# A change to a kernel

A Trainium2 kernel in raw Bass. Each change is traced through the code before it is run; then its result is given, and at the end why.

## The inputs

From the reference program:

~~~python
D_MODEL = 1024
BATCH = 1
SEQ = 512
DEPTH = 2
CHUNK = 64
Q_BLOCK = 128
N_MIXERS = 2
N_CONV_LAYERS = (DEPTH + 1) // 2
N_ATTN_LAYERS = DEPTH // 2
CONV_WIDTH = 31
N_HEADS = 8
HEAD_DIM = D_MODEL // N_HEADS // 2
V_DIM = 2 * HEAD_DIM
N_GROUPS = 4
EXPERTS_PER_GROUP = 8
N_EXPERTS = N_GROUPS * EXPERTS_PER_GROUP
TOP_K = 2
D_EXPERT = D_MODEL // 2
ROW_BLOCK = 256
EPS = 1e-6
kernel_name = "hybrid_conv_diffattn_hmoe"
_drawn_inputs = setup_inputs
def setup_inputs(seed: int = 0) -> dict:
    key = jax.random.key(seed)
    ks = iter(jax.random.split(key, 32))
    f32 = jnp.float32
    def nrm(shape, scale):
        return jax.random.normal(next(ks), shape, f32) * scale
    def gain(shape):
        return 1.0 + nrm(shape, 0.02)
    D, NC, NA = D_MODEL, N_CONV_LAYERS, N_ATTN_LAYERS
    return {
        "x": nrm((BATCH, SEQ, D), 1.0),
        "norm1_g": gain((DEPTH, D)),
        "norm2_g": gain((DEPTH, D)),
        "conv_w_in": nrm((NC, D, 2 * D), D ** -0.5),
        "conv_b_in": nrm((NC, 2 * D), 0.02),
        "conv_dw": nrm((NC, CONV_WIDTH, D), CONV_WIDTH ** -0.5),
        "conv_dw_b": nrm((NC, D), 0.02),
        "conv_ln_g": gain((NC, D)),
        "conv_ln_b": nrm((NC, D), 0.02),
        "conv_w_out": nrm((NC, D, D), D ** -0.5),
        "conv_b_out": nrm((NC, D), 0.02),
        "attn_w_qkv": nrm((NA, D, 3 * D), D ** -0.5),
        "attn_q_g": gain((NA, HEAD_DIM)),
        "attn_k_g": gain((NA, HEAD_DIM)),
        "attn_lq1": nrm((NA, HEAD_DIM), 0.1),
        "attn_lk1": nrm((NA, HEAD_DIM), 0.1),
        "attn_lq2": nrm((NA, HEAD_DIM), 0.1),
        "attn_lk2": nrm((NA, HEAD_DIM), 0.1),
        "attn_subln_g": gain((NA, V_DIM)),
        "attn_w_o": nrm((NA, D, D), D ** -0.5),
        "moe_w_grp": nrm((DEPTH, D, N_GROUPS), D ** -0.5),
        "moe_b_grp": nrm((DEPTH, N_GROUPS), 0.01),
        "moe_w_exp": nrm((DEPTH, D, N_EXPERTS), D ** -0.5),
        "moe_b_exp": nrm((DEPTH, N_EXPERTS), 0.01),
        "moe_w1": nrm((DEPTH, N_EXPERTS, D, D_EXPERT), D ** -0.5),
        "moe_w3": nrm((DEPTH, N_EXPERTS, D, D_EXPERT), D ** -0.5),
        "moe_w2": nrm((DEPTH, N_EXPERTS, D_EXPERT, D), D_EXPERT ** -0.5),
    }
def setup_inputs(seed=0):
    import zlib
    import numpy as np
    out = dict(_drawn_inputs(seed))
    spreads = {}
    factors = {'attn_q_g': 4.045,
     'attn_k_g': 3.078,
     'attn_lq1': 5.234,
     'attn_subln_g': 2.832,
     'moe_b_grp': 8.0,
     'moe_b_exp': 3.95}
    for name, (base, spread) in spreads.items():
        noise = np.random.default_rng([zlib.crc32(name.encode()), seed]).standard_normal(out[name].shape)
        drawn = base * np.exp(spread * noise) if base else spread * noise
        out[name] = __import__('jax').numpy.asarray(drawn.astype(out[name].dtype))
    for name, factor in factors.items():
        out[name] = (out[name] * factor).astype(out[name].dtype)
    return out
~~~

## The kernel

This version passes the check below. Parts that the changes do not touch are left out, as marked.

~~~python
import math
from contextlib import ExitStack
import concourse.bass as bass
from concourse import mybir
F32 = mybir.dt.float32
F16 = mybir.dt.float16
BF16 = mybir.dt.bfloat16
I32 = mybir.dt.int32
ALU = mybir.AluOpType
ACT = mybir.ActivationFunctionType
AX = mybir.AxisListType
P = 128
D = 1024
T = 512
NT = T // P
NC = D // P
EPS = 1e-6
# ... lines 18 to 23 stand in the diff
GROUPS = 4
PER_GROUP = 8
EXPERTS = GROUPS * PER_GROUP
D_EXPERT = 512
ROUTES = GROUPS + EXPERTS
SLOTS = 64
ASSIGN = 2 * T
OVER = (ASSIGN - 1) // (SLOTS + 1)
TILES = EXPERTS + OVER
STEPS = T // SLOTS - 1
RING = 6
UNIT = 4096
# ... lines 36 to 38 left out
MIX_UNITS = (6, 8)
MOE_UNITS = 3 * EXPERTS - 4
FIRST = (0, MIX_UNITS[0] + MOE_UNITS)
ROUTE_LOADS = 16 * (12 + 4 * LAYERS)
LAMBDA_INIT = 0.8 - 0.6 * math.exp(-0.3 * 1)
def trunk(nc, x, norm1_g, norm2_g, conv_w_in, conv_b_in, conv_dw, conv_dw_b, conv_ln_g, conv_ln_b,
# ... lines 45 to 50 left out
    def sem(name):
        return ctx.enter_context(nc.semaphore(name))
    with ctx:
        x_res = sb("x_res", [P, NT, D])
        hT = sb("hT", [P, NC, T])
# ... lines 56 to 58 left out
        area3 = sb("area3", [P, UNIT])
        scratch = sb("scratch", [P, 5632])
        ident = sb("ident", [P, P])
        ones = sb("ones", [P, P])
# ... lines 63 to 80 left out
        chan = sb("chan", [P, NC, TAPS + 5])
# ... lines 82 to 92 left out
        banks2 = [ctx.enter_context(nc.psum_tensor(f"banks{2 * i}_{2 * i + 1}", [P, 2, 512], F32)) for i in range(4)]
        bank = [banks2[i // 2][:, i % 2, :] for i in range(8)]
        xn_dram = [nc.dram_tensor(f"xn_dram{l}", [2 * T, D // 2], F32, kind="Internal").ap() for l in range(LAYERS)]
        y_dram = [nc.dram_tensor(f"y_dram{l}", [2 * ASSIGN, D // 2], F32, kind="Internal").ap() for l in range(LAYERS)]
# ... lines 97 to 102 left out
        unit_loaded = [sem(f"unit_loaded{i}") for i in range(RING)]
        extra_loaded = [sem(f"extra_loaded{k}") for k in range(4)]
        dve_chain, dve_taps = sem("dve_chain"), sem("dve_taps")
        act_chain = sem("act_chain")
        pool_chain = sem("pool_chain")
        ssq_done, std_done, xn_done = sem("ssq_done"), sem("std_done"), sem("xn_done")
        rstd_done = sem("rstd_done")
        xt_ready, xt_taken = sem("xt_ready"), sem("xt_taken")
        x_done = sem("x_done")
# ... lines 112 to 117 stand in the diff
        xn_stored, logits_ready, exp_in, exp_done = sem("xn_stored"), sem("logits_ready"), sem("exp_in"), sem("exp_done")
        picks_done, ranks_ready, hot_done, lists_ready, lists_done = (
            sem("picks_done"), sem("ranks_ready"), sem("hot_done"), sem("lists_ready"), sem("lists_done"))
        lists2_ready, lists2_done, ctl_done = sem("lists2_ready"), sem("lists2_done"), sem("ctl_done")
        qk_ready, qk_sq, q_ss, k_ss, q_copied, q_root, k_root, q_rs_done, k_done = (
            sem("qk_ready"), sem("qk_sq"), sem("q_ss"), sem("k_ss"), sem("q_copied"), sem("q_root"), sem("k_root"),
            sem("q_rs_done"), sem("k_done"))
        v_ready, v_done = sem("v_ready"), sem("v_done")
        s_ready, m_done, p_done, a_done = sem("s_ready"), sem("m_done"), sem("p_done"), sem("a_done")
        aT_ready, aT_done, o_ready, o_done, o_sq = sem("aT_ready"), sem("aT_done"), sem("o_ready"), sem("o_done"), sem("o_sq")
        on_std, on_done, oT_ready, oT_done = sem("on_std"), sem("on_done"), sem("oT_ready"), sem("oT_done")
# ... lines 129 to 155 left out
        def w_chunks(n):
            return unit(n).rearrange("p (c n) -> p c n", c=NC)
        xn = area1[:].rearrange("p (t f) -> p t f", t=NT)
        sq_ct = area1[:].rearrange("p (c t) -> p c t", c=NC)
        uT = area2[:].rearrange("p (c t) -> p c t", c=NC)
        chan_rows = area3[0:TAPS + 5, 0:D]
        b_wide = area2[:, 0:D]
        PAD = TAPS - 1
        u_buf = [scratch[:, b * (T + PAD):(b + 1) * (T + PAD)] for b in range(2)]
        base = 2 * (T + PAD)
        sg = [scratch[:, base + b * T:base + (b + 1) * T] for b in range(2)]
# ... lines 167 to 175 stand in the diff
        h_sb = [scratch[0:SLOTS, 3072 + s * 512:3584 + s * 512] for s in range(2)]
        hidT = [scratch[:, 4096 + s * 256:4352 + s * 256].rearrange("p (j k) -> p j k", j=4) for s in range(2)]
        y_sb = [scratch[:, 4608 + s * 512:5120 + s * 512] for s in range(2)]
        extra_units = (area3[:], hT[:].rearrange("p c t -> p (c t)"), area1[:], area2[:])
        r2 = lambda a, n: scratch[:, 3264 + a:3264 + a + n]
        lg_g = r2(0, NT * GROUPS).rearrange("p (t g) -> p t g", t=NT)
        lg_e = r2(16, NT * EXPERTS)
        sel = r2(256, NT * EXPERTS).rearrange("p (t e) -> p t e", t=NT)
# ... lines 184 to 187 left out
        both = r2(768, 64).bitcast(F16).rearrange("p (t e) -> p t e", t=NT)
# ... lines 189 to 206 left out
        ring3 = [area3[:, b * T:(b + 1) * T] for b in range(8)]
# ... lines 208 to 211 left out
        qk_sqb = [area1[:, c * T:(c + 1) * T] for c in range(2)]
        k_rs = area1[:, 4 * T:5 * T]
        k_std = area1[:, 2 * T:3 * T]
# ... lines 215 to 220 left out
        qk_bank = [bank[2], bank[3]]
        q_ss_bank = bank[4][:, 0:2 * NT]
        k_ss_bank = bank[0]
        v_bank, aT_bank, o_bank = bank[5], bank[6], bank[7]
# ... lines 225 to 236 left out
        def mix_bank(l, k):
            return bank[k % 4 + 2 * l]
        logit_bank = (bank[5], bank[1])
# ... lines 240 to 247 left out
        def _(sp):
            def mix_unit(n, src):
                sp.dma_start(w_chunks(n), src).then_inc(unit_loaded[n % RING], 16)
            def load_unit(dst, src, done):
                sp.dma_start(dst, src).then_inc(done, 16)
            def moe_weights(l, freed, meanwhile):
                n0 = FIRST[l] + MIX_UNITS[l]
# ... lines 255 to 263 left out
                def to_ring(r, src, *free):
                    n = n0 + r
                    sp.wait_ge(*free)
                    load_unit(unit(n), src, unit_loaded[n % RING])
                def to_extra(k, src, *free):
                    sp.wait_ge(*free)
                    load_unit(extra_units[k], src, extra_loaded[k])
# ... lines 271 to 277 left out
                to_extra(0, w3_of(2), mix_ready, 8 * (l + 1))
# ... lines 279 to 296 left out
                def over_tile(j, freed=None):
                    e = sp.value_load(ctl[0:1, bass.ds(j + 1, 1)], min_val=0, max_val=EXPERTS - 1)
                    for k, w in enumerate((w1_of(e), w3_of(e), w2_of(e))):
                        if freed:
                            sp.wait_ge(*freed[k])
                        load_unit(unit(n0 + MOE_UNITS + 3 + k), w, over_w[l] if k < 2 else over_w2[l])
# ... lines 303 to 315 left out
            for lo, hi in ((0, 16), (16, TAPS)):
                sp.dma_start(chan_rows[lo:hi, :], conv_dw[0, lo:hi]).then_inc(params_loaded, 16)
            parts = lambda ap: ap.rearrange("r (a n) -> r a n", a=16)
            for r, vec in enumerate((conv_dw_b, conv_ln_g, conv_ln_b, conv_b_in[:, 0:D], conv_b_in[:, D:2 * D])):
                sp.dma_start(parts(chan_rows[TAPS + r:TAPS + r + 1, :]), parts(vec)).then_inc(params_loaded, 16)
            mix_unit(0, cols_dram(w_in, 0))
            mix_unit(1, cols_dram(w_in, D))
            loaded(sp, 1)
            sp.dma_start(b_wide, conv_b_out.to_broadcast([P, D])).then_inc(bias_loaded, 16)
            mix_unit(2, cols_dram(w_in, 512))
            mix_unit(3, cols_dram(w_in, D + 512))
# ... lines 327 to 330 left out
            for s, (lo, vec) in enumerate(((0, attn_q_g), (64, attn_q_g), (0, attn_k_g), (64, attn_k_g))):
                sp.dma_start(qk_g[lo:lo + 64, s // 2:s // 2 + 1], vec[0].rearrange("(p o) -> p o", o=1)).then_inc(route_loaded, 16)
            sp.dma_start(sub_g[:], attn_subln_g[0].rearrange("(p o) -> p o", o=1)).then_inc(route_loaded, 16)
            for s, vec in enumerate((attn_lq1, attn_lk1, attn_lq2, attn_lk2)):
                sp.dma_start(lam_in[:, s, :], vec.to_broadcast([P, HEAD_DIM])).then_inc(route_loaded, 16)
# ... lines 336 to 341 left out
            n0 = FIRST[1]
            w_qkv, w_o = attn_w_qkv[0], attn_w_o[0]
            qkv_cols = (0, D, 2 * D, 512, D + 512, 2 * D + 512)
            done = main[0]
            def qkv_unit(n):
                mix_unit(n0 + n, cols_dram(w_qkv, qkv_cols[n]))
# ... lines 348 to 354 left out
            moe_weights(0, [(glu_ready, 4)] * 2 + [(glu_ready, 8)] * 2 + [(mix_ready, 4), (mix_ready, 8)], first_qkv)
# ... lines 356 to 362 left out
            for n in range(2):
                mix_unit(n0 + 6 + n, rows_dram(w_o, n * 512))
            moe_weights(1, [(v_ready, 4), (qk_ready, 15), (qk_ready, 16), (v_ready, 8), (mix_ready, 12), (mix_ready, 16)],
# ... lines 366 to 371 left out
        def _(pool):
            g = nc.gpsimd
            linked = [0]
            def link(ins):
                linked[0] += 1
                ins.then_inc(pool_chain, 1)
                pool.wait_ge(pool_chain, linked[0])
            g.memset(eps[:], EPS).then_inc(eps_ready, 1)
            link(g.memset(ones[:], 1.0))
# ... lines 381 to 390 left out
            for b in range(2):
                link(g.memset(u_buf[b][:, 0:PAD], 0.0))
# ... lines 393 to 398 left out
            link(g.memset(ident[:], 0.0))
            link(g.affine_select(out=ident[:], in_=ident[:], compare_op=ALU.not_equal, fill=1.0, base=0,
                                 pattern=[[-1, P]], channel_multiplier=1))
            link(g.memset(ones16[:], 1.0))
            link(g.affine_select(out=before16[:], in_=ones16[:], compare_op=ALU.is_gt, fill=0.0, base=0,
                                 pattern=[[1, P]], channel_multiplier=-1))
            g.memset(step_count[:], 0.0).then_inc(consts_ready, 1)
            pool.wait_ge(bias_loaded, 16)
            for t in range(NT):
# ... lines 408 to 414 stand in the diff
                    if w > 1:
                        pool.wait_ge(tap_added, k - 1)
                    g.tensor_tensor(pacc[ct % 2], pacc[ct % 2], tap[(k - 1) % TAP_BUFS], ALU.add).then_inc(tap_added, 1)
            def moe_rows(l):
                m, o = main[l], over[l]
                def gather(s, e, wait_at):
                    g.tensor_copy(at_in[:, s:s + 1], rows_in[:, bass.ds(e, 1)]).then_inc(at_copied[l], 1)
                    pool.wait_ge(at_copied[l], wait_at)
                    alone(pool)
                    g.indirect_dma_start(out=xe[s], out_offset=None, in_=xn_dram[l][:, :],
                                         in_offset=bass.IndirectOffsetOnAxis(ap=at_in[:, s:s + 1], axis=0),
                                         bounds_check=2 * T - 1, oob_is_err=False).then_inc(xe_loaded[l][s], 16)
# ... lines 427 to 441 left out
                for s in range(2):
                    g.indirect_dma_start(out=xe[s], out_offset=None, in_=xn_dram[l][:, :],
                                         in_offset=bass.IndirectOffsetOnAxis(ap=rows_in[:, s:s + 1], axis=0),
                                         bounds_check=2 * T - 1, oob_is_err=False).then_inc(xe_loaded[l][s], 16)
# ... lines 446 to 456 left out
                def over_gather(j):
# ... lines 458 to 460 left out
                    g.indirect_dma_start(out=xe[0], out_offset=None, in_=xn_dram[l][:, :],
                                         in_offset=bass.IndirectOffsetOnAxis(ap=at_in[:, 0:1], axis=0),
                                         bounds_check=2 * T - 1, oob_is_err=False).then_inc(over_xe[l], 16)
# ... lines 464 to 491 left out
        def _(act):
            a = nc.scalar
            linked = [0]
            def link(ins):
                linked[0] += 1
                ins.then_inc(act_chain, 1)
                act.wait_ge(act_chain, linked[0])
            act.wait_ge(eps_ready, 1)
            link(a.activation(small_at(21), eps[:], ACT.Sqrt))
            def norm_stats(n, t):
# ... lines 502 to 506 left out
                a.activation(std[:, t:t + 1], ssq[:, t:t + 1], ACT.Sqrt, bias=eps[:], scale=1.0 / D).then_inc(std_done, 1)
            def normalise(n, t):
                act.wait_ge(rstd_done, 4 * n + t + 1)
                a.activation(xn[:, t, :].rearrange("p (h q j) -> p h q j", h=2, j=4),
                             x_res[:, t, :].rearrange("p (q h j) -> p h q j", h=2, j=4), ACT.Copy,
                             scale=rstd[:, t:t + 1]).then_inc(xn_done, 1)
            for t in range(NT):
                norm_stats(N_PRE[0], t)
                normalise(N_PRE[0], t)
            def squares(ct):
                act.wait_ge(conv_done, ct + 1)
                a.activation(sq_ct[:, ct, :], uT[:, ct, :], ACT.Square).then_inc(sq_done, 1)
            act.wait_ge(chan_taken, 1)
            def gate(ct):
# ... lines 521 to 528 stand in the diff
                for w in range(POOL_TAPS):
                    k = ct * (POOL_TAPS - 1) + w - 1
                    dst = pacc[ct % 2] if w == 0 else tap[k % TAP_BUFS]
# ... lines 532 to 542 stand in the diff
                act.wait_ge(ln_x, ct + 1)
                a.activation(uT[:, ct, :], uT[:, ct, :], ACT.Silu, bias=chan[:, ct, TAPS + 2:TAPS + 3],
                             scale=chan[:, ct, TAPS + 1:TAPS + 2]).then_inc(ln_done, 1)
            def route(l):
                n = N_MOE[l]
                for t in range(NT):
                    norm_stats(n, t)
                    normalise(n, t)
                    act.wait_ge(xn_done, 4 * n + t + 1)
# ... lines 552 to 557 left out
            def silu_of(sems, s, e1):
                act.wait_ge(sems["up_ready"], e1)
                a.activation(s_sb[s][SLOTS:P, :], bank[2 + s][0:SLOTS, :], ACT.Silu).then_inc(sems["silu_done"], 1)
            def take_y(sems, s, e1):
                act.wait_ge(sems["y_ready"], e1)
                a.activation(y_sb[s], bank[6 + s][:], ACT.Copy).then_inc(sems["y_taken"], 1)
# ... lines 564 to 600 left out
            def qk_square(h, c):
                act.wait_ge(qk_ready, 2 * h + c + 1)
                a.activation(qk_sqb[c], qk_bank[c][:], ACT.Square).then_inc(qk_sq, 1)
                if c == 0:
                    a.activation(qT[h % 2], qk_bank[0][:], ACT.Copy).then_inc(q_copied, 1)
            def take_v(h):
# ... lines 607 to 609 left out
                a.activation(vh[h % 2].rearrange("p b f -> p (b f)"), v_bank[:], ACT.Copy).then_inc(v_done, 1)
            def probabilities(i):
# ... lines 612 to 616 left out
                for c in range(2):
                    a.activation(p_sb[i % 3][:, c, 0:W], score[:, c, 0:W], ACT.Exp, bias=mx_scaled[:, i % 4, c:c + 1],
                                 scale=q_rs[h % 2][:, 2 * b + c:2 * b + c + 1],
# ... lines 620 to 627 left out
            def take_aT(i):
# ... lines 629 to 632 left out
                a.activation(aT[i % 2][:, 0:P * (b + 1)], aT_bank[:, 0:P * (b + 1)], ACT.Copy).then_inc(aT_done, 1)
            for h, g, e in attention_steps():
# ... lines 635 to 654 left out
                if e is not None:
                    act.wait_ge(o_sq, NT * (e + 1))
                    cols = slice(NT * e, NT * (e + 1))
                    a.activation(o_std[:, cols], o_ssq[:, cols], ACT.Sqrt, bias=eps[:], scale=1.0 / P).then_inc(on_std, 1)
                if h is not None:
                    act.wait_ge(q_ss, h + 1)
                    a.activation(q_std, q_ss_bank, ACT.Sqrt, bias=eps[:], scale=1.0 / HEAD_DIM).then_inc(q_root, 1)
                    act.wait_ge(k_ss, h + 1)
                    a.activation(k_std, k_ss_bank[:], ACT.Sqrt, bias=eps[:], scale=1.0 / HEAD_DIM).then_inc(k_root, 1)
# ... lines 664 to 667 left out
        def _(dve):
            v = nc.vector
            linked = [0]
            def link(ins):
                linked[0] += 1
                ins.then_inc(dve_chain, 1)
                dve.wait_ge(dve_chain, linked[0])
            def invert_rms(n, t):
                dve.wait_ge(std_done, 4 * n + t + 1)
                v.reciprocal(rstd[:, t:t + 1], std[:, t:t + 1]).then_inc(rstd_done, 1)
            def take_hT(n, t):
                for h in range(2):
                    dve.wait_ge(xt_ready, 8 * n + 2 * t + h + 1)
                    v.tensor_tensor(hT[:, 4 * h:4 * h + 4, t * P:(t + 1) * P],
                                    bank[6 + h][:].rearrange("p (j t) -> p j t", j=4),
                                    norm_g[:, n, 4 * h:4 * h + 4].unsqueeze(2).to_broadcast([P, 4, P]),
                                    ALU.mult).then_inc(xt_taken, 1)
# ... lines 685 to 691 left out
            tap_count = [0]
            dve.wait_ge(chan_ready, 1)
            link(v.tensor_copy(chan[:], bank[5][:, 0:NC * (TAPS + 5)].rearrange("p (c r) -> p c r", c=NC)))
            v.memset(small_at(20), 0.0).then_inc(chan_taken, 1)
            def gated(ct):
                ub = u_buf[ct % 2]
                dve.wait_ge(gate_done, ct + 1)
                if ct >= 2:
                    dve.wait_ge(tap_made, (ct - 1) * POOL_TAPS)
                v.scalar_tensor_tensor(ub[:, PAD:PAD + T], bank[2 * (ct % 2)][:], chan[:, ct, TAPS + 3:TAPS + 4], sg[ct % 2],
                                       ALU.add, ALU.mult).then_inc(u_done, 1)
            gated(0)
            for ct in range(NC):
# ... lines 705 to 711 stand in the diff
                        dve.wait_ge(bias_added, NT)
                    if k >= 2:
                        dve.wait_ge(dve_taps, k0 + k - 1)
                    elif ct >= 1:
                        dve.wait_ge(conv_done, ct)
                    if k < 2:
                        ins = v.tensor_scalar(acc, ub[:, w:w + T], chan[:, ct, w:w + 1],
                                              chan[:, ct, TAPS:TAPS + 1] if k == 0 else 0.0, ALU.mult, ALU.add)
# ... lines 720 to 743 stand in the diff
                for n in range(2):
                    for t in range(NT):
                        k = NT * n + t
                        dve.wait_ge(mix_ready, 8 * l + k + 1)
                        xs = x_res[:, t, n * 512:(n + 1) * 512]
                        ins = v.tensor_tensor(xs, xs, mix_bank(l, k)[:], ALU.add)
                        if n == 0:
                            ins.then_inc(mix_taken, 1)
# ... lines 752 to 757 left out
            def route(l):
                bt = lambda ap, k: ap.unsqueeze(2).to_broadcast([P, ap.shape[1], k])
# ... lines 760 to 763 left out
                iota_g = iota_exp[:, 0:GROUPS].unsqueeze(1).to_broadcast([P, NT, GROUPS])
                iota_e = iota_exp[:].unsqueeze(1).to_broadcast([P, NT, EXPERTS])
                index_g = iota_tile[:, 0:GROUPS].unsqueeze(1).to_broadcast([P, NT, GROUPS])
                index_e = iota_tile[:, 0:EXPERTS].unsqueeze(1).to_broadcast([P, NT, EXPERTS])
                link(v.tensor_reduce(v4(0), lg_g, AX.X, ALU.max))
                link(v.tensor_tensor(g_dif, lg_g, bt(v4(0), GROUPS), ALU.subtract))
                v.tensor_scalar(g_eq, g_dif, 0.0, None, ALU.is_ge).then_inc(exp_in, 1)
                dve.wait_ge(exp_in, 2 * l + 1)
                link(v.scalar_tensor_tensor(g_cand, g_eq, -99.0, index_g, ALU.mult, ALU.add))
                link(v.tensor_reduce(v4(1), g_cand, AX.X, ALU.min))
                link(v.tensor_tensor(g_eq, iota_g, bt(v4(1), GROUPS), ALU.is_equal))
                link(v.tensor_scalar(g_eq, g_eq, BIG, -BIG, ALU.mult, ALU.add))
                link(v.tensor_tensor(sel.rearrange("p t e -> p (t e)").rearrange("p (k e) -> p k e", e=PER_GROUP),
                                     lg_e.rearrange("p (k e) -> p k e", e=PER_GROUP),
                                     bt(g_eq.rearrange("p t g -> p (t g)"), PER_GROUP), ALU.add))
                for k in range(2):
# ... lines 780 to 782 left out
                    link(v.scalar_tensor_tensor(tmp, tmp, -99.0, index_e, ALU.mult, ALU.add))
                    link(v.tensor_reduce(v8(0)[:, k * NT:(k + 1) * NT], tmp, AX.X, ALU.min))
                    link(v.tensor_tensor(pick[k], iota_e, bt(v8(0)[:, k * NT:(k + 1) * NT], EXPERTS), ALU.is_equal))
                    if k == 0:
                        link(v.scalar_tensor_tensor(sel, pick[0], -BIG, sel, ALU.mult, ALU.add))
                v.tensor_tensor(both, pick[0], pick[1], ALU.add).then_inc(picks_done, 1)
                v.tensor_tensor(v4(3), v4(5), v4(2), ALU.subtract).then_inc(exp_in, 1)
                dve.wait_ge(ranks_ready, l + 1)
                link(v.tensor_copy(rank, bank[4][:, 0:P].rearrange("p (t e) -> p t e", t=NT)))
                link(v.tensor_copy(count, bank[4][:, P:P + EXPERTS]))
                cmp_e = cmp.rearrange("p (e s) -> p e s", s=STEPS)
                link(v.tensor_tensor(cmp_e, bt(count, STEPS), steps[:].unsqueeze(1).to_broadcast([P, EXPERTS, STEPS]), ALU.is_gt))
                link(v.tensor_reduce(tiles_e, cmp_e, AX.X, ALU.add))
                link(v.tensor_tensor_scan(tiles_inc, ones[:, 0:EXPERTS], tiles_e, 0.0, ALU.mult, ALU.add))
                link(v.tensor_tensor(tiles_base, tiles_inc, tiles_e, ALU.subtract))
                two = lambda ap: ap.unsqueeze(1).to_broadcast([P, 2, NT * EXPERTS])
                eight = lambda ap: ap.rearrange("p (a e) -> p a e", e=EXPERTS)
                link(v.tensor_tensor(tmp2.rearrange("p (k n) -> p k n", k=2), picks.rearrange("p (k n) -> p k n", k=2),
                                     two(rank.rearrange("p t e -> p (t e)")), ALU.mult))
                link(v.tensor_reduce(v8(1), eight(tmp2), AX.X, ALU.add))
                link(v.tensor_tensor(eight(tmp2), eight(picks), tiles_base.unsqueeze(1).to_broadcast([P, 2 * NT, EXPERTS]), ALU.mult))
                link(v.tensor_reduce(v8(2), eight(tmp2), AX.X, ALU.add))
                cmp_a = cmp[:, 0:2 * NT * STEPS].rearrange("p (a s) -> p a s", s=STEPS)
                link(v.tensor_tensor(cmp_a, bt(v8(1), STEPS), steps[:].unsqueeze(1).to_broadcast([P, 2 * NT, STEPS]), ALU.is_ge))
                link(v.tensor_reduce(v8(3), cmp_a, AX.X, ALU.add))
                link(v.scalar_tensor_tensor(v8(4), v8(3), -float(SLOTS), v8(1), ALU.mult, ALU.add))
                link(v.tensor_scalar(v8(0), v8(0), 99.0, None, ALU.add))
                link(v.scalar_tensor_tensor(v8(5), v8(3), float(EXPERTS - 1), v8(2), ALU.add, ALU.add))
                link(v.tensor_tensor(v8(5), v8(5), v8(0), ALU.subtract))
                link(v.scalar_tensor_tensor(v8(5), v8(3), 0.0, v8(5), ALU.is_gt, ALU.mult))
                link(v.tensor_tensor(v8(5), v8(5), v8(0), ALU.add))
                link(v.tensor_tensor(hot_slot, iota_slot[:].unsqueeze(1).to_broadcast([P, 2 * NT, P]), bt(v8(4), P), ALU.is_equal))
                link(v.tensor_tensor(hot_tile, iota_tile[:].unsqueeze(1).to_broadcast([P, 2 * NT, TILES]), bt(v8(5), TILES), ALU.is_equal))
                v.tensor_tensor(hot_token, hot_tile, bt(token2[:].rearrange("p k t -> p (k t)"), TILES), ALU.mult).then_inc(hot_done, 1)
                dve.wait_ge(hot_done, 2 * l + 1)
                v.tensor_tensor(hot_tile, hot_tile, bt(assign2[:].rearrange("p k t -> p (k t)"), TILES), ALU.mult).then_inc(hot_done, 1)
                dve.wait_ge(lists_ready, l + 1)
                v.tensor_scalar(rows_in[:], bank[4][:, 256:256 + TILES], far_in[:], None, ALU.add).then_inc(lists_done, 1)
                oc = over_cmp[0:1, :].rearrange("p (j e) -> p j e", e=EXPERTS)
                link(v.tensor_tensor(oc, tiles_inc[0:1, :].unsqueeze(1).to_broadcast([1, OVER, EXPERTS]),
                                     iota_tile[0:1, 0:OVER].unsqueeze(2).to_broadcast([1, OVER, EXPERTS]), ALU.is_le))
                link(v.tensor_reduce(over_e[0:1, 1:OVER + 1], oc, AX.X, ALU.add))
# ... lines 825 to 827 left out
                v.tensor_scalar(rows_out[:], bank[6][:, 0:TILES], far_out[:], None, ALU.add).then_inc(lists2_done, 1)
                dve.wait_ge(exp_done, 2 * l + 1)
                link(v.tensor_reduce(v4(6), g_exp, AX.X, ALU.add))
                dve.wait_ge(exp_done, 2 * l + 2)
                link(v.tensor_scalar(v4(7), v4(4), 1.0, None, ALU.add))
                link(v.tensor_tensor(v4(6), v4(6), v4(7), ALU.mult))
                link(v.reciprocal(gates[:, 0, :], v4(6)))
                link(v.tensor_tensor(gates[:, 1, :], gates[:, 0, :], v4(4), ALU.mult))
            def take_xT(l, sems, s, e1):
                n = N_MOE[l]
                dve.wait_ge(sems["xT_ready"], e1)
                v.tensor_tensor(xeT[s].rearrange("p j h k -> p (j h) k"),
                                bank[s][:].rearrange("p (c k) -> p c k", k=SLOTS),
                                gain_jh[n], ALU.mult).then_inc(sems["xT_taken"], 1)
            def hidden(sems, s, e1):
                dve.wait_ge(sems["silu_done"], e1)
                v.tensor_tensor(h_sb[s], s_sb[s][SLOTS:P, :], bank[2 + s][SLOTS:P, :], ALU.mult).then_inc(sems["h_done"], 1)
            def take_hid(sems, s, e1):
                dve.wait_ge(sems["hid_ready"], e1)
                v.tensor_copy(hidT[s].rearrange("p j k -> p (j k)"), bank[4 + s][:, 0:256]).then_inc(sems["hid_taken"], 1)
            gain_jh = {}
            for l in range(LAYERS):
                n = N_MOE[l]
                g8 = gain_sb[:, l, :]
                gain_jh[n] = g8.unsqueeze(2).to_broadcast([P, NC, SLOTS])
            def experts(l):
# ... lines 854 to 874 left out
                for t in range(NT):
                    dve.wait_ge(y_loaded[t], 16 * (l + 1))
                    for k in range(2):
                        ins = v.scalar_tensor_tensor(x_res[:, t, :], y_in[t][:, k * D:(k + 1) * D], gates[:, k, t:t + 1],
                                                     x_res[:, t, :], ALU.mult, ALU.add)
# ... lines 880 to 897 left out
            link(v.tensor_scalar(qk_g[:, 1:2], qk_g[:, 1:2], qk_g[:, 0:1], HEAD_DIM ** -0.5, ALU.mult, ALU.mult))
            link(v.tensor_scalar(sub_g[:], sub_g[:], 1.0 - LAMBDA_INIT, None, ALU.mult))
            for c in range(2):
                link(v.tensor_tensor(lam_in[:, 2 * c, :], lam_in[:, 2 * c, :], lam_in[:, 2 * c + 1, :], ALU.mult))
                ins = v.tensor_reduce(lam_t[:, c:c + 1], lam_in[:, 2 * c, :], AX.X, ALU.add)
# ... lines 903 to 907 left out
            link(v.tensor_tensor(neg_lam, lam_t[:, 3:4], lam_t[:, 2:3], ALU.subtract))
            link(v.tensor_scalar(neg_lam, neg_lam, -LAMBDA_INIT, None, ALU.add))
            def maxima(i):
# ... lines 911 to 914 left out
                v.tensor_tensor(mx_scaled[:, i % 4, :], mx[:, i, :], q_rs[h % 2][:, 2 * b:2 * b + 2], ALU.mult).then_inc(m_done, 1)
            def combine(i):
                W = P * (pairs[i][1] + 1)
                dve.wait_ge(p_done, 2 * i + 2)
                v.reciprocal(o_r[:, i:i + 1], ps[:, i, 0:1])
                link(v.reciprocal(r1c[:, i:i + 1], ps[:, i, 1:2]))
                link(v.tensor_scalar(r1c[:, i:i + 1], ps[:, i, 0:1], r1c[:, i:i + 1], neg_lam, ALU.mult, ALU.mult))
                if i >= 2:
                    dve.wait_ge(aT_ready, i - 1)
                v.scalar_tensor_tensor(a_sb[i % 2][:, 0:W], p_sb[i % 3][:, 1, 0:W], r1c[:, i:i + 1],
                                       p_sb[i % 3][:, 0, 0:W], ALU.mult, ALU.add).then_inc(a_done, 1)
            def take_o(i):
                h, b = pairs[i]
                dve.wait_ge(o_ready, i + 1)
                v.tensor_scalar(oh[h % 2][:, b, :], o_bank[:, 0:P], o_r[:, i:i + 1], None, ALU.mult).then_inc(o_done, 1)
            def scale_q(h):
                dve.wait_ge(q_root, h + 1)
                v.reciprocal(q_rs[h % 2], q_std).then_inc(q_rs_done, 1)
            def norm_k(h):
                dve.wait_ge(k_root, h + 1)
                link(v.reciprocal(k_rs, k_std))
                v.scalar_tensor_tensor(kT[h % 2], qk_bank[1][:], qk_g[:, 1:2], k_rs, ALU.mult, ALU.mult).then_inc(k_done, 1)
            for h, g, e in attention_steps():
# ... lines 938 to 952 left out
                if e is not None:
                    dve.wait_ge(on_std, e + 1)
                    cols = slice(NT * e, NT * (e + 1))
                    link(v.reciprocal(o_rn[:, cols], o_std[:, cols]))
                    v.tensor_tensor(oh[e % 2], oh[e % 2], o_rn[:, cols].unsqueeze(2).to_broadcast([P, NT, P]),
                                    ALU.mult).then_inc(on_done, 1)
# ... lines 959 to 962 left out
                if e is not None:
                    dve.wait_ge(oT_ready, e + 1)
                    v.tensor_scalar(oT[:, e, :], aT_bank[:], sub_g[:], None, ALU.mult).then_inc(oT_done, 1)
# ... lines 966 to 969 left out
        def _(pe):
            mm = nc.tensor.matmul
            def transpose_xn(n, t):
                pe.wait_ge(xn_done, 4 * n + t + 1)
                for h in range(2):
# ... lines 975 to 977 left out
                    for j in range(4):
                        last = nc.tensor.transpose(bank[6 + h][:, j * P:(j + 1) * P],
                                                   xn[:, t, h * 512 + j:h * 512 + j + 509:4], ident[:])
                    last.then_inc(xt_ready, 1)
            def stay_warm(n, dst):
                for _ in range(n):
                    mm(dst[:], ident[:], x_res[:, 0, 0:512], start=True, stop=True)
            def project(dst, w, src, cols, start=True, stop=True):
                for c in range(NC):
                    last = mm(dst, w[:, c, cols], src[:, c, :], start=start and c == 0, stop=stop and c == NC - 1)
                return last
            pe.wait_ge(consts_ready, 1)
            for t in range(NT):
# ... lines 991 to 998 stand in the diff
                for ct in range(NC):
                    last = nc.tensor.transpose(bank[5][:, ct * R:(ct + 1) * R], chan_rows[:, ct * P:(ct + 1) * P], ident[0:R, 0:R])
                last.then_inc(chan_ready, 1)
            pe.wait_ge(xt_taken, 8)
            for ct in range(NC):
                ua, ug = (0, 1) if ct < 4 else (2, 3)
                loaded(pe, ua)
                loaded(pe, ug)
                if ct >= 2:
                    pe.wait_ge(u_done, ct - 1)
                cols = slice((ct % 4) * P, (ct % 4 + 1) * P)
                project(bank[2 * (ct % 2)][:], w_chunks(ua), hT, cols)
                last = project(bank[2 * (ct % 2) + 1][:], w_chunks(ug), hT, cols)
                last.then_inc(glu_ready, 1)
                if ct == 0:
                    columns()
                if ct == 3:
                    pe.wait_ge(chan_taken, 1)
# ... lines 1017 to 1028 stand in the diff
                        if n == 1:
# ... lines 1030 to 1036 stand in the diff
                        if n == 1 and t >= 1:
                            transpose_xn(N_MOE[l], t - 1)
                        if n == 1 and t >= 2:
                            logits(l, t - 2)
                transpose_xn(N_MOE[l], NT - 1)
                logits(l, NT - 2)
                logits(l, NT - 1)
            def logits(l, t):
                if l == 0 and t == 0:
                    pe.wait_ge(route_loaded, ROUTE_LOADS)
                dst = logit_bank[l][:, t * ROUTES:(t + 1) * ROUTES]
                pe.wait_ge(xt_taken, 8 * N_MOE[l] + 2 * t + 2)
                for c in range(NC):
                    mm(dst, hT[:, c, t * P:(t + 1) * P], w_route[:, l, c, :], start=c == 0, stop=False)
                last = mm(dst, ones[0:1, :], b_route[:, l, :], start=False, stop=True)
                if t == NT - 1:
                    last.then_inc(logits_ready, 1)
            def route(l):
                pe.wait_ge(picks_done, l + 1)
                for t in range(NT):
                    for u in range(t + 1):
                        mm(bank[4][:, t * EXPERTS:(t + 1) * EXPERTS], ones16[:] if u < t else before16[:], both[:, u, :],
                           start=u == 0, stop=u == t)
                for u in range(NT):
                    last = mm(bank[4][:, P:P + EXPERTS], ones16[:], both[:, u, :], start=u == 0, stop=u == NT - 1)
                last.then_inc(ranks_ready, 1)
                pe.wait_ge(hot_done, 2 * l + 1)
                for a in range(2 * NT):
                    last = mm(bank[4][:, 256:256 + TILES], hot_slot[:, a, :], hot_token[:, a, :], start=a == 0, stop=a == 2 * NT - 1)
                last.then_inc(lists_ready, 1)
                pe.wait_ge(hot_done, 2 * l + 2)
                for a in range(2 * NT):
                    last = mm(bank[6][:, 0:TILES], hot_slot[:, a, :], hot_tile[:, a, :], start=a == 0, stop=a == 2 * NT - 1)
                last.then_inc(lists2_ready, 1)
                stay_warm(4, bank[7])
            def rows_T(sems, s):
                for j in range(4):
                    last = nc.tensor.transpose(bank[s][:, j * P:(j + 1) * P], xe[s][:, j:j + 509:4], ident[:])
                last.then_inc(sems["xT_ready"], 1)
            def up(sems, s, w1, w3, e1):
                pe.wait_ge(sems["xT_taken"], e1)
                w1c, w3c = (w.rearrange("p (c n) -> p c n", c=NC) for w in (w1, w3))
                for h in range(2):
                    for j in range(4):
                        c = 4 * h + j
                        for q, w in ((0, w1c), (1, w3c)):
                            last = mm(bank[2 + s][q * SLOTS:(q + 1) * SLOTS, :], xeT[s][:, j, h, :], w[:, c, :],
                                      start=c == 0, stop=c == NC - 1)
                return last
            def hid_T(sems, s, e1):
                pe.wait_ge(sems["h_done"], e1)
                alone(pe)
                for j in range(4):
                    last = nc.tensor.transpose(bank[4 + s][:, j * SLOTS:(j + 1) * SLOTS], h_sb[s][:, j:j + 509:4],
                                               ident[0:SLOTS, 0:SLOTS])
                last.then_inc(sems["hid_ready"], 1)
            def down(sems, s, w2, e1):
                pe.wait_ge(sems["hid_taken"], e1)
                w2c = w2.rearrange("p (j n) -> p j n", j=4)
                for j in range(4):
                    for q in range(2):
                        last = mm(bank[6 + s][q * SLOTS:(q + 1) * SLOTS, :], hidT[s][:, j, :], w2c[:, j, q * 512:(q + 1) * 512],
                                  start=j == 0, stop=j == 3)
                return last
            def experts(l):
                m = main[l]
                n0 = FIRST[l] + MIX_UNITS[l]
                def in_ring(r, i=0):
                    n = n0 + r
# ... lines 1106 to 1145 left out
                n1 = n0 + MOE_UNITS + 3
# ... lines 1147 to 1156 left out
            mix_out(0, 4, uT)
# ... lines 1158 to 1163 left out
            n0 = FIRST[1]
            pe.wait_ge(xt_taken, 8 * (N_PRE[1] + 1))
            def qk_half(h, c, half):
                u = n0 + 3 * (h // 4) + c
# ... lines 1168 to 1171 left out
                for k in range(4 * half, 4 * half + 4):
                    last = mm(qk_bank[c][:], w_chunks(u)[:, k, (h % 4) * P:(h % 4 + 1) * P], hT[:, k, :], start=k == 0, stop=k == NC - 1)
                if half == 1:
                    last.then_inc(qk_ready, 1)
            def q_squares(h):
# ... lines 1177 to 1179 left out
                for t in range(NT):
                    last = mm(q_ss_bank[:, 2 * t:2 * t + 2], qk_sqb[0][:, t * P:(t + 1) * P], halves[:, 0:HEAD_DIM + 1:HEAD_DIM],
                              start=True, stop=True)
                last.then_inc(q_ss, 1)
            def k_squares(h):
                pe.wait_ge(qk_sq, 2 * h + 2)
                pe.wait_ge(q_copied, h + 1)
                mm(k_ss_bank[:], halves[:], qk_sqb[1], start=True, stop=True).then_inc(k_ss, 1)
            def v_half(h, half):
                u = n0 + 3 * (h // 4) + 2
# ... lines 1190 to 1193 left out
                for t in (2 * half, 2 * half + 1):
                    for k in range(NC):
                        last = mm(v_bank[:, t * P:(t + 1) * P], hT[:, k, t * P:(t + 1) * P],
                                  w_chunks(u)[:, k, (h % 4) * P:(h % 4 + 1) * P], start=k == 0, stop=k == NC - 1)
                if half == 1:
                    last.then_inc(v_ready, 1)
            def scores(i):
# ... lines 1201 to 1207 left out
                for c in range(2):
                    lo, hi = c * HEAD_DIM, (c + 1) * HEAD_DIM
                    mm(score[:, c, 0:W], qT[h % 2][lo:hi, b * P:(b + 1) * P], kT[h % 2][lo:hi, 0:W], start=True, stop=False,
                       skip_group_check=True)
                for c in range(2):
                    last = mm(score[:, c, W - CHUNK:W], mask_row[:], mask_col[:], start=False, stop=True,
                              skip_group_check=True)
                last.then_inc(s_ready, 1)
            def transposed(i):
# ... lines 1217 to 1220 left out
                if b == 0 and h >= 2:
                    pe.wait_ge(oT_done, h - 1)
                for k in range(b + 1):
                    last = nc.tensor.transpose(aT_bank[:, k * P:(k + 1) * P], a_sb[i % 2][:, k * P:(k + 1) * P], ident[:])
                last.then_inc(aT_ready, 1)
            def weighted(i):
# ... lines 1227 to 1232 left out
                for k in range(b + 1):
                    last = mm(o_bank[:, 0:P], aT[i % 2][:, k * P:(k + 1) * P], vh[h % 2][:, k, :], start=k == 0, stop=k == b)
                last.then_inc(o_ready, 1)
            def output_T(e):
# ... lines 1237 to 1239 left out
                for b in range(NT):
                    last = nc.tensor.transpose(aT_bank[:, b * P:(b + 1) * P], oh[e % 2][:, b, :], ident[:])
                last.then_inc(oT_ready, 1)
            def output_ahead(c):
                if c == 0:
                    loaded(pe, n0 + 6)
                    pe.wait_ge(v_done, HEADS)
                pe.wait_ge(oT_done, c + 1)
                for k in range(ahead[1]):
                    mm(mix_bank(1, k)[:], oT[:, c, k * P:(k + 1) * P], w_chunks(n0 + 6)[:, c, :], start=c == 0, stop=False)
# ... lines 1250 to 1301 left out
            mix_out(1, n0 + 6, oT)
# ... lines 1303 to 1309 left out
def kernel(**inputs):
# ... lines 1311 to 1319 left out
    args.append(nc.dram_tensor("out_x", (1, T, D), F32, kind="ExternalOutput").ap())
    trunk(nc, *args)
    return run_bass_kernel_spmd(nc, [arrays], core_ids=[0]).results[0]["out_x"]
~~~

## The check

Each version is built for the chip and then run in the instruction-level simulator with its race detector on. The run must end, and the outputs must be finite and agree with the reference within bounds. A version can fail by a data race, a semaphore race, a deadlock, NaN or inf, wrong values, a read of memory that it has not written, or a refusal by the build. The simulator fills memory that was never written with NaN and refuses most reads of bytes that still belong to an earlier tile. The race detector takes semaphore waits and drains, with what follows from them, as order. Queue order serves between TensorE's matmuls and transposes, except in the row-tile case below; on another engine it does not order a compute instruction's write after an earlier compute instruction's read, whatever the distance. It also counts as data races, when nothing orders them, two engines on one PSUM bank and 32-partition quadrant, reads included; two matmuls from different row tiles of one tiling mode into one bank and quadrant; and two Pool instructions in which different Q7 cores both read or both write the same 16 partitions, the cores being counted from each operand's start partition. A wait on an engine's compute instruction covers its earlier compute instructions. Most reads of SBUF or PSUM bytes last written under another tensor's name are refused, padding included.

## Change 1, to the kernel above

~~~diff
--- before.py
+++ after.py
@@ -18,6 +18,8 @@
 TAPS = 31
 TAP_BUFS = 3
 POOL_TAPS = 12
+PE_TAPS = 21
+ROWS = 32
 HEADS = 8
 HEAD_DIM = 64
 CHUNK = 64
@@ -112,6 +114,7 @@
         chan_ready, chan_taken = sem("chan_ready"), sem("chan_taken")
         glu_ready, gate_done, u_done = sem("glu_ready"), sem("gate_done"), sem("u_done")
         tap_made, tap_added, conv_done, sq_done = sem("tap_made"), sem("tap_added"), sem("conv_done"), sem("sq_done")
+        diag_done, pe_taps_done, ln_rs, ln_wide = sem("diag_done"), sem("pe_taps_done"), sem("ln_rs"), sem("ln_wide")
         stats_ready, ln_var, ln_std, ln_x, ln_done = sem("stats_ready"), sem("ln_var"), sem("ln_std"), sem("ln_x"), sem("ln_done")
         bias_loaded, bias_added = sem("bias_loaded"), sem("bias_added")
         mix_ready, mix_taken = sem("mix_ready"), sem("mix_taken")
@@ -167,9 +170,9 @@
         tap = [scratch[:, base + (2 + b) * T:base + (3 + b) * T] for b in range(TAP_BUFS)]
         pacc = [scratch[:, base + (5 + b) * T:base + (6 + b) * T] for b in range(2)]
         sums = (bank[6], bank[7])
-        ln_mu = area3[:, 1024:1024 + T]
-        ln_r = area3[:, 1024 + T:1024 + 2 * T]
-        ln_t = area3[:, 1024 + 2 * T:1024 + 3 * T]
+        diag = [area3[:, w * P:(w + 1) * P] for w in range(PE_TAPS)]
+        ln_mu, ln_r, ln_t = (area3[:, (PE_TAPS + k) * P:(PE_TAPS + k + 1) * P] for k in range(3))
+        mu_wide, r_wide = bank[6], bank[7]
         xe = [scratch[:, s * 512:(s + 1) * 512] for s in range(2)]
         xeT = [scratch[:, 1024 + s * 512:1536 + s * 512].rearrange("p (j h k) -> p j h k", j=4, h=2) for s in range(2)]
         s_sb = [scratch[:, 2048 + s * 512:2560 + s * 512] for s in range(2)]
@@ -408,7 +411,7 @@
                 pool.wait_ge(xn_done, t + 1)
                 g.tensor_tensor(x_res[:, t, :], x_res[:, t, :], b_wide, ALU.add).then_inc(bias_added, 1)
             k = 0
-            for ct in range(NC):
+            for ct in range(NC - 1):
                 for w in range(1, POOL_TAPS):
                     k += 1
                     pool.wait_ge(tap_made, ct * POOL_TAPS + w + 1)
@@ -521,8 +524,14 @@
                 act.wait_ge(glu_ready, ct + 1)
                 a.activation(sg[ct % 2], bank[2 * (ct % 2) + 1][:], ACT.Sigmoid,
                              bias=chan[:, ct, TAPS + 4:TAPS + 5]).then_inc(gate_done, 1)
+            def next_diag():
+                w = diags[0]
+                if w < PE_TAPS:
+                    a.activation(diag[w], ident[:], ACT.Copy, scale=chan[:, NC - 1, w:w + 1]).then_inc(diag_done, 1)
+                diags[0] += 1
+            diags = [0]
             gate(0)
-            for ct in range(NC):
+            for ct in range(NC - 1):
                 act.wait_ge(u_done, ct + 1)
                 if ct >= 2:
                     act.wait_ge(conv_done, ct - 1)
@@ -532,11 +541,16 @@
                     if w >= 1 and k >= TAP_BUFS:
                         act.wait_ge(tap_added, k - TAP_BUFS + 1)
                     a.activation(dst, u_buf[ct % 2][:, w:w + T], ACT.Copy, scale=chan[:, ct, w:w + 1]).then_inc(tap_made, 1)
-                    if w == POOL_TAPS // 2 and ct + 1 < NC:
+                    if w == (POOL_TAPS // 2 if ct < NC - 2 else 4):
                         gate(ct + 1)
-                if ct >= 1:
+                    if 1 <= ct < NC - 2 and w % 2 == 1 and w >= 3:
+                        next_diag()
+                    if ct == NC - 2 and w == 5:
+                        squares(ct - 1)
+                if 1 <= ct < NC - 2:
                     squares(ct - 1)
-            squares(NC - 1)
+            for ct in (NC - 2, NC - 1):
+                squares(ct)
             act.wait_ge(ln_var, 1)
             a.activation(ln_r, ln_t, ACT.Sqrt, bias=eps[:]).then_inc(ln_std, 1)
             for ct in range(NC):
@@ -705,7 +719,8 @@
                 ub = u_buf[ct % 2]
                 dve.wait_ge(u_done, ct + 1)
                 k0 = tap_count[0]
-                for k, w in enumerate(range(POOL_TAPS, TAPS)):
+                taps = range(POOL_TAPS if ct < NC - 1 else PE_TAPS, TAPS)
+                for k, w in enumerate(taps):
                     acc = sums[k % 2]
                     dst = uT[:, ct, :] if w == TAPS - 1 else acc
                     if ct == 0 and w >= TAPS - 2:
@@ -720,24 +735,32 @@
                     else:
                         ins = v.scalar_tensor_tensor(dst, ub[:, w:w + T], chan[:, ct, w:w + 1], acc, ALU.mult, ALU.add)
                     ins.then_inc(dve_taps, 1)
-                tap_count[0] += TAPS - POOL_TAPS
-                if ct + 1 < NC:
+                    if ct == NC - 2 and k == 3:
+                        gated(NC - 1)
+                tap_count[0] += len(taps)
+                if ct + 1 < NC - 1:
                     gated(ct + 1)
                 dve.wait_ge(dve_taps, tap_count[0])
-                dve.wait_ge(tap_added, (ct + 1) * (POOL_TAPS - 1))
-                last = sums[(TAPS - POOL_TAPS) % 2]
-                link(v.tensor_tensor(last, pacc[ct % 2], last, ALU.add))
-                v.tensor_tensor(uT[:, ct, :], uT[:, ct, :], last, ALU.add).then_inc(conv_done, 1)
+                last = sums[len(taps) % 2]
+                if ct < NC - 1:
+                    dve.wait_ge(tap_added, (ct + 1) * (POOL_TAPS - 1))
+                    link(v.tensor_tensor(last, pacc[ct % 2], last, ALU.add))
+                    v.tensor_tensor(uT[:, ct, :], uT[:, ct, :], last, ALU.add).then_inc(conv_done, 1)
+                else:
+                    link(v.tensor_tensor(uT[:, ct, :], uT[:, ct, :], last, ALU.add))
+                    dve.wait_ge(pe_taps_done, 1)
+                    v.tensor_tensor(uT[:, ct, :], uT[:, ct, :], bank[0][:], ALU.add).then_inc(conv_done, 1)
             dve.wait_ge(stats_ready, 1)
-            link(v.tensor_scalar(ln_mu, bank[4][:], 1.0 / D, None, ALU.mult))
+            link(v.tensor_scalar(ln_mu, bank[4][:, 0:P], 1.0 / D, None, ALU.mult))
             link(v.tensor_tensor(ln_t, ln_mu, ln_mu, ALU.mult))
-            link(v.scalar_tensor_tensor(ln_t, bank[5][:], 1.0 / D, ln_t, ALU.mult, ALU.subtract))
+            link(v.scalar_tensor_tensor(ln_t, bank[5][:, 0:P], 1.0 / D, ln_t, ALU.mult, ALU.subtract))
             v.tensor_scalar(ln_t, ln_t, 0.0, None, ALU.max).then_inc(ln_var, 1)
             dve.wait_ge(ln_std, 1)
-            link(v.reciprocal(ln_r, ln_r))
+            v.reciprocal(ln_r, ln_r).then_inc(ln_rs, 1)
+            dve.wait_ge(ln_wide, 1)
             for ct in range(NC):
-                link(v.tensor_tensor(uT[:, ct, :], uT[:, ct, :], ln_mu, ALU.subtract))
-                v.tensor_tensor(uT[:, ct, :], uT[:, ct, :], ln_r, ALU.mult).then_inc(ln_x, 1)
+                link(v.tensor_tensor(uT[:, ct, :], uT[:, ct, :], mu_wide, ALU.subtract))
+                v.tensor_tensor(uT[:, ct, :], uT[:, ct, :], r_wide, ALU.mult).then_inc(ln_x, 1)
             def add_mix(l):
                 if l == 0:
                     dve.wait_ge(bias_added, NT)
@@ -991,8 +1014,23 @@
                 transpose_xn(N_PRE[0], t)
             def stats(ct):
                 pe.wait_ge(sq_done, ct + 1)
-                mm(bank[4][:], ones[:], uT[:, ct, :], start=ct == 0, stop=ct == NC - 1)
-                return mm(bank[5][:], ones[:], sq_ct[:, ct, :], start=ct == 0, stop=ct == NC - 1)
+                for dst, src in ((bank[4], uT), (bank[5], sq_ct)):
+                    for t in range(NT):
+                        last = mm(dst[t * ROWS:(t + 1) * ROWS, 0:P], ones[:, 0:ROWS], src[:, ct, t * P:(t + 1) * P],
+                                  start=ct == 0, stop=ct == NC - 1)
+                return last
+            def last_taps(lo, hi):
+                if lo == 0:
+                    pe.wait_ge(diag_done, PE_TAPS)
+                    pe.wait_ge(u_done, NC)
+                for w in range(lo, hi):
+                    last = mm(bank[0][:], diag[w], u_buf[(NC - 1) % 2][:, w:w + T], start=w == 0, stop=w == PE_TAPS - 1)
+                return last
+            def spread(dst, src):
+                for t in range(NT):
+                    last = mm(dst[:, t * P:(t + 1) * P], ident[:, t * ROWS:t * ROWS + 1].to_broadcast([P, P]), src,
+                              start=True, stop=True)
+                return last
             def columns():
                 pe.wait_ge(params_loaded, 16 * 7)
                 R = TAPS + 5
@@ -1017,12 +1055,26 @@
                 if ct >= 3:
                     stats(ct - 3)
             stats(NC - 3)
+            last_taps(0, PE_TAPS - 4)
             stats(NC - 2)
+            last_taps(PE_TAPS - 4, PE_TAPS).then_inc(pe_taps_done, 1)
             stats(NC - 1).then_inc(stats_ready, 1)
+            pe.wait_ge(ln_var, 1)
+            spread(mu_wide, ln_mu)
+            pe.wait_ge(ln_rs, 1)
+            spread(r_wide, ln_r).then_inc(ln_wide, 1)
             def mix_out(l, n0, src):
                 for n in range(2):
                     loaded(pe, n0 + n)
-                for n in range(2):
+                if l == 0:
+                    for c in range(NC):
+                        pe.wait_ge(ln_done, c + 1)
+                        for t in range(NT):
+                            last = mm(mix_bank(l, t)[:], src[:, c, t * P:(t + 1) * P], w_chunks(n0)[:, c, :],
+                                      start=c == 0, stop=c == NC - 1)
+                            if c == NC - 1:
+                                last.then_inc(mix_ready, 1)
+                for n in range(1 - l, 2):
                     for t in range(NT):
                         k = NT * n + t
                         dst = mix_bank(l, k)
@@ -1030,7 +1082,7 @@
                             pe.wait_ge(mix_taken, NT * l + t + 1)
                         for c in range(NC - 1 if k < ahead[l] else 0, NC):
                             if k == 0:
-                                pe.wait_ge((ln_done, oT_done)[l], c + 1)
+                                pe.wait_ge(oT_done, c + 1)
                             last = mm(dst[:], src[:, c, t * P:(t + 1) * P], w_chunks(n0 + n)[:, c, :],
                                       start=c == 0, stop=c == NC - 1)
                         last.then_inc(mix_ready, 1)
~~~

### Trace

**1. Hunks in order.**
- Constants `PE_TAPS = 21`, `ROWS = 32`.
- Semaphores `diag_done`, `pe_taps_done`, `ln_rs`, `ln_wide`.
- `diag` takes area3 columns 0..2687; `ln_mu`, `ln_r`, `ln_t` shrink to 128 columns at 2688..3071; `mu_wide`, `r_wide` are banks 6 and 7.
- Pool adds taps for ct 0..6 only.
- ACT: `next_diag`, taps for ct 0..6, `gate(7)` at w=4, `squares(5)` at w=5 of ct 6, `squares(6)` and `squares(7)` at the end.
- DVE: ct 7 runs taps 21..30, `gated(7)` moves into ct 6, bank 0 is added, and the LN reads PSUM.
- PE: `stats` in four quadrants, `last_taps`, `spread`.
- `mix_out(0)` runs n=0 with c outermost; `k == 0` now waits on `oT_done` only.

**2. area3.** The last column is 24*128 = 3072, within 4096. Does `diag` overwrite `chan_rows` (columns 0..1023) too soon? ACT passes `act.wait_ge(chan_taken, 1)` first. That follows `chan_ready`, which follows the PE transposes reading `chan_rows`. `ident` is Pool-written before `consts_ready`; PE waits on that before its first matmul, and ACT waits on `glu_ready`, so it is ordered. The later overwrite `to_extra(0, ..., mix_ready, 8)` comes after every PE read of diag.

**3. Diag count.** The condition is `1 <= ct < 6`, w odd and >= 3, giving w = 3,5,7,9,11, five calls. Totals after ct 1..5 are 5, 10, 15, 20, 25; the cap at 21 leaves exactly 21 increments. PE waits for 21, so the count is met before ct 6.

**4. ACT order at ct 6.** It waits `u_done` 7 and `conv_done` 5. `gate(7)` after tap w=4 waits `glu_ready` 8. PE at ct 7 needs `u_done` 6 (`gated(5)`) and, from ct 6, `stats(3)` with `sq_done` 4, given by `squares(3)` in ACT ct 4. No cycle. `sg[1]` is rewritten only after `gated(5)` read it, through the same `u_done` 6. `squares(5)` then waits `conv_done` 6, which needs `tap_added` 66; ACT has already made all of ct 5's taps. `sq_done` increments still come in channel order 0..7.

**5. DVE `gated(7)` at ct 6, k=3.** It waits `gate_done` 8 and `tap_made` 72, which is ct 0..5, so ACT is finished with `u_buf[1]`. DVE's own ct 5 reads of that buffer need a wait, since queue order does not place a write after a read: `dve.wait_ge(dve_taps, tap_count[0])` at the end of ct 5 closes it. Could ACT be stuck behind DVE here? ACT's wait before w=4 is `tap_added`, which Pool raises without DVE. The tap waits `k0 + k - 1` are unaffected, as `gated` does not touch `dve_taps`. `gated(7)` runs once, because `ct + 1 < NC - 1` excludes ct 6.

**6. DVE ct 7.** k0 = 7*19 = 133 and there are ten taps. k=0 writes `sums[0]` with the bias, k=1 `sums[1]`; k=8 ends the even chain in `sums[0]`; k=9 takes `sums[1]` into uT. `last = sums[10 % 2]` is `sums[0]`, the right one. The wait for 143 precedes the sum, the first add is linked, and bank 0 is the only PSUM input of the second add. Taps 0..20 on PE and 21..30 on DVE make 31. Pool's 77 additions are all awaited at ct 6.

**7. `last_taps`.** Bank 0 was written for ct 6 and read by `gated(6)`; PE waits `u_done` 8, which covers that. `u_buf[1]` is complete then, and its padding was memset before `consts_ready`. The diagonal stationary gives out[m] = w[m]*u[m]. Start is at w=0 and stop at w=20; the `stats(6)` matmuls between go to banks 4 and 5, so bank 0's written bits survive. Deadlock: `stats(6)` needs `sq_done` 7, so `conv_done` 7, which does not need PE's last four taps. Then `pe_taps_done`, `conv_done` 8, `squares(7)`, `stats(7)`. The chain moves.

**8. `stats` in quadrants.** Out is [32, 128] at partitions 0, 32, 64, 96, K = 128, so there is one row tile throughout. Four groups are open in one bank. The Trainium skill's PSUM page says `first_mm` clears bits per bank and written quadrant, so each start at ct 0 clears only its own quadrant. `up` already interleaves two open groups at partitions 0 and 64 of one bank without `skip_group_check`. Bank 5's old channel transposes are copied out before `stats(0)`: `pe.wait_ge(chan_taken, 1)` at ct 3. Every partition of columns 0..127 is written before DVE reads `[:, 0:P]`.

**9. LN and `spread`.** Row t*32 of `ln_mu` holds tokens t*128..t*128+127. The stationary `ident[:, 32t]` broadcast over 128 columns gives out[m, j] = ln_mu[32t, j], finite and right. The four starts per bank use disjoint columns and nothing accumulates, so clearing bits loses no data. Is the stride-0 stationary legal? It keeps the partition step on dim 0 and a free step of 0, an ordinary element step. DVE's last reads of banks 6 and 7 precede `ln_var`, which PE waits for. `ln_r` goes ACT `ln_std`, DVE reciprocal `ln_rs`, PE. DVE reads both wide banks only after `ln_wide` on PE's final matmul; matmuls complete in program order, so bank 6 is covered. uT is rewritten after `stats_ready`, and each subtract is linked before its multiply.

**10. `mix_out`.** For l=0, four groups sit in banks 0..3, each started at c=0. Bank 0's DVE read precedes `conv_done` 8; banks 2 and 3 were read by `gated(7)` and `gate(7)`, and `gated(1)`-style reads of bank 1's partner are older still. All lie before `ln_done` 1. DVE's remaining LN reads are in banks 6 and 7, apart from these. `mix_ready` rises four times at c=7, then four for n=1, total 8 as before. n=1 runs once via `range(1, 2)`, and l=1 keeps both n. Transposes into banks 6 and 7 wait on `xn_done`, after DVE's `add_mix`. `ahead` is defined in unseen lines; for l=0, k is now at least 4.

**11. Correction to step 10.** Bank 1's last reader is ACT's `gate(6)`, covered by `gate_done` 7 and then `u_done` 7, not by `gated(1)`.

**12. Weighing.** No fault was found. The riskiest access is the early `gated(7)` write into `u_buf[1]`, closed by `tap_made` 72 and the ct 5 `dve_taps` wait; next is the four-quadrant accumulation, closed by per-quadrant clearing. What remains is a builder objection to the broadcast stationary or the 32-column tiles. The forecast is a pass.

Verdict before the run: it passes the check (chance of passing: 87 in 100).

### Result

The version passed the check. It also gave the right result on a Trainium2 chip.

## Why change 1 passed

A near version failed with a data race:

~~~text
PsumBankConflict: PSUM bank conflict (core 0): PE WRITE(banks6_7) and the earlier PE WRITE(banks6_7) both use PSUM bank 6, partitions 0-31, and nothing orders them: the earlier instruction is PE instruction #254 and engine PE is only synchronized with PE instructions through #253. PSUM collision: two Tensor Engine matmuls from different row tiles (stationary operands at SBUF partitions 0 and 32, tiling mode 32x128) write the same PSUM bank quadrant (partitions 0-127 and 0-127) without ordering. The PE array runs different row tiles of one tiling mode concurrently; on trn2 this is NRT error 1004 (PSUM_COLLISION) at 4 or more fp32 columns per matmul and silently wrong sums at 1-2 columns.
[cut]
~~~

From that version to this one:

~~~diff
--- before.py
+++ after.py
@@ -1029,5 +1029,5 @@
             def spread(dst, src):
                 for t in range(NT):
-                    last = mm(dst[:, t * P:(t + 1) * P], ones[t * ROWS:t * ROWS + 1, :], src[t * ROWS:t * ROWS + 1, :],
+                    last = mm(dst[:, t * P:(t + 1) * P], ident[:, t * ROWS:t * ROWS + 1].to_broadcast([P, P]), src,
                               start=True, stop=True)
                 return last
~~~

The riskiest place is `spread`. It fills bank 6 and then bank 7 with four matmuls each, every one writing all 128 partitions and nothing waiting between the four of one bank. As the four are of one tiling mode, that is safe only if all four use the same row tile.

The near version took one row per matmul, `ones[t * ROWS:t * ROWS + 1, :]` against `src[t * ROWS:t * ROWS + 1, :]`. Its operands start at partitions 0, 32, 64 and 96. The message names the first pair, at 0 and 32 in tiling mode 32x128, both writing bank 6. The Trainium skill's PSUM page states the deciding rule: two TensorE writes from different row tiles of one tiling mode into one bank and quadrant collide. Disjoint columns do not help.

The passing line uses `ident[:, t * ROWS:t * ROWS + 1].to_broadcast([P, P])` with the whole of `src`. The contraction covers 128 partitions, so there is one row tile and TensorE's order suffices. The identity column selects row `t * ROWS`. The other 127 rows are multiplied by zero, and they are finite because `stats` writes 32 identical rows in each quadrant for columns 0 to 127. The matmuls of `stats` also contract over 128 partitions, so their four output quadrants are column tiles only.

The trace in hindsight. The forecast was right. Step 9 decided it in part: it derives the identity-column selection and matmul order, but asks only whether the stride-0 stationary is legal and never tests `spread` for row tiles. Step 8 makes that test for `stats` alone ("there is one row tile throughout"). Step 12 therefore ranks `gated(7)` above the place where the near version failed.

Step 10's "`gated(1)`-style reads of bank 1's partner" is false: `gated(1)` reads bank 2, and bank 1's partner is bank 0. Step 11 already names `gate(6)` as bank 1's last reader. The other numbers recount correctly. The result settles the doubts about the broadcast stationary and the 32-column tiles. In the remark on `ahead`, that k is at least 4 for layer 0 follows from the diff; the value of `ahead[0]` is not printed.

To carry over. When a change adds several matmuls into one PSUM bank, compare the start partition and height of their contraction operands. If they fall in different row tiles of one tiling mode and write the same quadrant, disjoint output columns and TensorE issue order do not make them safe.
